# A change to a kernel

A Trainium2 kernel in Tile. Each change is traced through the code before it is run; then its result is given, and at the end why.

## The inputs

From the reference program:

~~~python
D_MODEL = 2048
BATCH = 1
SEQ = 512
DEPTH = 1
ATTN_HEAD_DIM = 64
D_ATTN = D_MODEL // 2
N_ATTN_HEADS = D_ATTN // ATTN_HEAD_DIM
ROT_DIM = ATTN_HEAD_DIM // 4
ROPE_THETA = 500000.0
DILATED_PATTERNS = ((128, 1), (512, 4), (2048, 16))
ATTN_BLOCK = 128
SSM_HEAD_DIM = 64
D_SSM = D_MODEL // 2
N_SSM_HEADS = D_SSM // SSM_HEAD_DIM
SSM_GROUPS = 4
SSM_STATE = 128
CONV_WIDTH = 4
SSD_CHUNK = 128
D_CONV = D_SSM + 2 * SSM_GROUPS * SSM_STATE
DT_MIN = 1e-3
DT_MAX = 1e-1
D_MIX = D_ATTN + D_SSM
D_IN = 3 * D_ATTN + D_SSM + D_CONV + N_SSM_HEADS
N_MEM = 256
N_CROSS_HEADS = 4
CROSS_HEAD_DIM = 128
D_CROSS = N_CROSS_HEADS * CROSS_HEAD_DIM
D_FF = 4 * D_MODEL
EPS = 1e-6
kernel_name = "hymba_ssd_dilated_attn_memxattn_sqrelu"
_drawn_inputs = setup_inputs
def setup_inputs(seed: int = 0) -> dict:
    key = jax.random.key(seed)
    ks = jax.random.split(key, 26)
    f32 = jnp.float32
    def nrm(k, shape, scale):
        return jax.random.normal(k, shape, f32) * scale
    def gain(k, shape):
        return 1.0 + 0.02 * jax.random.normal(k, shape, f32)
    dt0 = jnp.exp(jax.random.uniform(ks[9], (DEPTH, N_SSM_HEADS), f32, math.log(DT_MIN), math.log(DT_MAX)))
    return {
        "x": nrm(ks[0], (BATCH, SEQ, D_MODEL), 1.0),
        "mem": nrm(ks[1], (BATCH, N_MEM, D_MODEL), 1.0),
        "positions": jnp.broadcast_to(jnp.arange(SEQ, dtype=jnp.int32), (BATCH, SEQ)),
        "g_mix": gain(ks[2], (DEPTH, D_MODEL)),
        "w_in": nrm(ks[3], (DEPTH, D_MODEL, D_IN), D_MODEL ** -0.5),
        "g_q": gain(ks[4], (DEPTH, ATTN_HEAD_DIM)),
        "g_k": gain(ks[5], (DEPTH, ATTN_HEAD_DIM)),
        "g_attn_out": gain(ks[6], (DEPTH, D_ATTN)),
        "conv_w": nrm(ks[7], (DEPTH, CONV_WIDTH, D_CONV), CONV_WIDTH ** -0.5),
        "conv_b": nrm(ks[8], (DEPTH, D_CONV), 0.02),
        "dt_bias": dt0 + jnp.log(-jnp.expm1(-dt0)),
        "a_log": jnp.log(jax.random.uniform(ks[10], (DEPTH, N_SSM_HEADS), f32, 1.0, 16.0)),
        "d_skip": 1.0 + 0.1 * jax.random.normal(ks[11], (DEPTH, N_SSM_HEADS), f32),
        "g_ssm_out": gain(ks[12], (DEPTH, D_SSM)),
        "w_out": nrm(ks[13], (DEPTH, D_MIX, D_MODEL), D_MIX ** -0.5),
        "g_cross": gain(ks[14], (DEPTH, D_MODEL)),
        "g_mem": gain(ks[15], (DEPTH, D_MODEL)),
        "w_cq": nrm(ks[16], (DEPTH, D_MODEL, D_CROSS), D_MODEL ** -0.5),
        "w_ckv": nrm(ks[17], (DEPTH, D_MODEL, 2 * D_CROSS), D_MODEL ** -0.5),
        "g_cq": gain(ks[18], (DEPTH, CROSS_HEAD_DIM)),
        "g_ck": gain(ks[19], (DEPTH, CROSS_HEAD_DIM)),
        "w_co": nrm(ks[20], (DEPTH, D_CROSS, D_MODEL), D_CROSS ** -0.5),
        "g_mlp": gain(ks[21], (DEPTH, D_MODEL)),
        "w_up": nrm(ks[22], (DEPTH, D_MODEL, D_FF), D_MODEL ** -0.5),
        "w_down": nrm(ks[23], (DEPTH, D_FF, D_MODEL), D_FF ** -0.5),
    }
def setup_inputs(seed=0):
    import zlib
    import numpy as np
    out = dict(_drawn_inputs(seed))
    spreads = {}
    factors = {'g_q': 5.86,
     'g_k': 5.041,
     'g_attn_out': 5.111,
     'conv_b': 3.896,
     'g_ssm_out': 5.409,
     'g_cross': 8.0,
     'g_mem': 8.0,
     'g_cq': 8.0,
     'g_ck': 8.0,
     'g_mlp': 10.027}
    for name, (base, spread) in spreads.items():
        noise = np.random.default_rng([zlib.crc32(name.encode()), seed]).standard_normal(out[name].shape)
        drawn = base * np.exp(spread * noise) if base else spread * noise
        out[name] = jnp.asarray(drawn.astype(out[name].dtype))
    for name, factor in factors.items():
        out[name] = (out[name] * factor).astype(out[name].dtype)
    return out
~~~

## The kernel

This version passes the check below. Parts that the changes do not touch are left out, as marked.

~~~python
from contextlib import ExitStack
import numpy as np
import concourse.bass as bass
import concourse.tile as tile
from concourse import mybir
from concourse._compat import with_exitstack
F32 = mybir.dt.float32
F32R = mybir.dt.float32r
I32 = mybir.dt.int32
AF = mybir.ActivationFunctionType
OP = mybir.AluOpType
AX = mybir.AxisListType
S = 512
D = 2048
NT = 4
NK = 16
NH = 16
FF = 8192
FCH = 1024
EPS = 1e-6
MAGIC = 12582912.0
TWO_PI = 2.0 * np.pi
C_COL, C_ID, C_TRI, C_FREQ, C_SEL, C_ROW, C_MASK = 0, 192, 320, 448, 456, 472, 640
# ... lines 24 to 26 left out
def pack_vectors(inputs):
# ... lines 28 to 38 left out
    for name in ("g_q", "g_k", "dt_bias", "a_log"):
        n = inputs[name].shape[1]
        c[:, o:o + n] = inputs[name]
        o += n
    c[:, C_ID:C_ID + 128] = np.eye(128, dtype=np.float32)
    for col, dblk in enumerate((3, 2, 1, 0)):
        dist = dblk * 128 + i[:, None] - i[None, :]
        n = (((dist >= 0) & (dist <= 128)).astype(np.float64)
             + ((dist >= 0) & (dist % 4 == 0)) + ((dist >= 0) & (dist % 16 == 0)))
        c[:, C_MASK + col * 128:C_MASK + (col + 1) * 128] = np.where(n > 0, -np.log(np.maximum(n, 1)), 1e30)
    c[:, C_TRI:C_TRI + 128] = i[:, None] <= i[None, :]
    c[:, C_FREQ:C_FREQ + 8] = (500000.0 ** (-2.0 * np.arange(8) / 16.0)).astype(np.float32)
    c[:32, C_SEL:C_SEL + 16] = np.concatenate([np.eye(16), np.eye(16)])
    return c
def pack_rows(w, n):
    k, m = w.shape
    return np.ascontiguousarray(w.reshape(k // 256, 2, 128, m // n, n).transpose(3, 0, 2, 1, 4))
# ... lines 56 to 61 stand in the diff
    return {
        "vec": pack_vectors(inputs),
        "x": np.ascontiguousarray(inputs["x"][0]),
        "xT": np.ascontiguousarray(inputs["x"][0].T),
        "memT": np.ascontiguousarray(inputs["mem"][0].T.reshape(8, 2, 128, 256).transpose(0, 2, 1, 3)),
        "pos": np.ascontiguousarray(inputs["positions"][0].reshape(4, 128).T),
        "wqk": pack_rows(w[:, :2048], 512),
        "wv0": pack_rows(v[:, :320], 320),
        "wv1": pack_rows(v[:, 320:640], 320),
        "wv2": pack_rows(v[:, 640:], 400),
        "wzx": pack_cols(w[:, 3072:6144]),
        "wout": pack_rows(inputs["w_out"][0], 512),
# ... lines 74 to 95 stand in the diff
        return pp.tile([128, 512], F32, name=tag, tag=tag, bufs=MMB if tag == "mm" else 8 - MMB)
    def h3(ap, a):
        return ap.rearrange("p (a b) -> p a b", a=a)
    act.preload_act_table_set("natural_log_exp_and_others")
    cst = cp.tile([128, C_COLS], F32, name="cst")
    nc.sync.dma_start(cst[:, :C_ID], vec[:, :C_ID])
    ident = cst[:, C_ID:C_ID + 128]
    nmask = cst[:, C_MASK:C_MASK + 512]
# ... lines 104 to 109 stand in the diff
    for name, n in COL_VECTORS + (("w0", 16), ("w1", 16), ("w2", 16), ("w3", 16), ("d_skip", 8)):
        cols[name] = cst[:, o:o + n]
        o += n
    c_mix, c_cross, c_mem, c_mlp = (cols[n] for n in ("g_mix", "g_cross", "g_mem", "g_mlp"))
    c_attn, c_ssm, c_ck, c_cb, dsk = (cols[n] for n in ("g_attn_out", "g_ssm_out", "g_ck", "conv_b", "d_skip"))
# ... lines 115 to 117 left out
    def rsqrt(dst, ssq, n):
        w = ssq.shape[1]
        v, y, t = small(w, "v"), small(w, "y"), small(w, "t")
        dve.tensor_scalar(v, ssq, 1.0 / n, EPS, op0=OP.mult, op1=OP.add)
        act.activation(y, v, AF.Ln)
        act.activation(y, y, AF.Exp, scale=-0.5)
        dve.tensor_tensor(t, y, y, OP.mult)
        dve.scalar_tensor_tensor(t, t, -0.5, v, op0=OP.mult, op1=OP.mult)
        dve.scalar_tensor_tensor(dst, t, 1.5, y, op0=OP.add, op1=OP.mult)
# ... lines 127 to 130 left out
        act.activation(y, y, AF.Exp, scale=-0.5)
# ... lines 132 to 135 left out
    def split(src, w=512):
        hi, lo = big(F32R), big(F32R)
        act.activation(hi[:, :w], src, AF.Copy)
        dve.tensor_tensor(lo[:, :w], src, hi[:, :w].bitcast(F32), OP.subtract)
        return hi, lo
    def split_scaled(ps, col, w=512):
        hi, lo = big(F32R), big(F32R)
        act.activation(hi[:, :w], ps, AF.Copy, scale=col)
        dve.scalar_tensor_tensor(lo[:, :w], ps, col, hi[:, :w].bitcast(F32), op0=OP.mult, op1=OP.subtract)
        return hi, lo
    def load(src):
        a, n = src.shape[1], src.shape[2]
        raw = wp.tile([128, 1024], F32, name="wr", tag="wr", bufs=WR)[:, :a * n]
# ... lines 149 to 159 stand in the diff
        pe.matmul(ps, l[0], r[1], start=False, stop=False)
        pe.matmul(ps, l[1], r[0], start=False, stop=stop)
    def gemm_rows(acts, w, nt=NT, ahead=(), hooks=None):
        n, nk = w.shape[3], 2 * w.shape[0]
        ps = [bank("mm") for _ in range(nt)]
# ... lines 165 to 171 stand in the diff
                for t in range(nt):
                    ts = slice(t * 128, t * 128 + 128)
                    mm3(ps[t][:, :n], (acts[k + kk][0][:, ts], acts[k + kk][1][:, ts]),
                        (wh[:, kk, :], wl[:, kk, :]), k + kk == 0, k + kk == nk - 1)
        return ps
    def gemm_cols(acts, w):
        ps = bank("mm")
        nk = len(acts)
        for k in range(0, nk, 8):
            wh, wl = weights(w[k // 8])
            for kk in range(8):
                mm3(ps, (wh[:, kk, :], wl[:, kk, :]), acts[k + kk], k + kk == 0, k + kk == nk - 1)
        return ps
    def transposes(dst, srcs):
        for i, src in enumerate(srcs):
            pe.transpose(dst[:, i * 128:i * 128 + src.shape[0]], src, ident)
    def token_sums(sq, nt):
        p, s = bank(), small(nt, "ts")
        for t in range(nt):
# ... lines 191 to 212 stand in the diff
            act.activation(xt_raw[d], xt_raw[d], AF.Square)
            if d:
                dve.tensor_tensor(xt_raw[0], xt_raw[0], xt_raw[d], OP.add)
        for step in rope_steps[i]:
            step()
        if i == 6:
            act.activation(aneg, aneg, AF.Exp)
# ... lines 220 to 230 stand in the diff
    cqs = cp.tile([128, 1], F32, name="cqs")
    freq = cst[:, C_FREQ:C_FREQ + 8]
    ang, red, jk, sn, cs, zz = (small(32, n) for n in ("ang", "red", "jk", "sn", "cs", "zz"))
    def ts(out_, in_, a, b=None, op0=OP.mult, op1=OP.add):
        if b is None:
            return lambda: dve.tensor_scalar(out_, in_, a, None, op0=op0)
        return lambda: dve.tensor_scalar(out_, in_, a, b, op0=op0, op1=op1)
    def stt(out_, in0, sc, in1, op0=OP.mult, op1=OP.add):
        return lambda: dve.scalar_tensor_tensor(out_, in0, sc, in1, op0=op0, op1=op1)
    def tt(out_, in0, in1, op=OP.mult):
        return lambda: dve.tensor_tensor(out_, in0, in1, op)
    def cpy(out_, in_):
        return lambda: dve.tensor_copy(out_, in_)
    r_ = [ts(cqs, cols["g_cq"], 128.0 ** -0.5), ts(gq_b, gq_b, -(64.0 ** -0.5)), cpy(pos_f, pos_i),
# ... lines 245 to 253 left out
    p1 = 6.28125
    p2 = float(np.round((TWO_PI - p1) * 2.0 ** 21) / 2.0 ** 21)
    p3 = float(TWO_PI - p1 - p2)
    r_ += [stt(ang, jk, -pc, ang) for pc in (p1, p2, p3)]
    r_ += [ts(ang, ang, 0.25), tt(zz, ang, ang), ts(sn, zz, 1.0 / 362880.0)]
    r_ += [stt(sn, sn, cf, zz, OP.add, OP.mult) for cf in (-1.0 / 5040.0, 1.0 / 120.0, -1.0 / 6.0)]
    r_ += [stt(sn, sn, 1.0, ang, OP.add, OP.mult), ts(cs, zz, -1.0 / 3628800.0)]
    r_ += [stt(cs, cs, cf, zz, OP.add, OP.mult) for cf in (1.0 / 40320.0, -1.0 / 720.0, 1.0 / 24.0, -0.5)]
    r_ += [ts(cs, cs, 1.0, op0=OP.add)]
    for _ in range(2):
        r_ += [tt(zz, sn, sn), stt(sn, sn, 2.0, cs, OP.mult, OP.mult), ts(cs, zz, -2.0, 1.0)]
    r_ += [cpy(rope_c[:, :, i, :], h3(cs, 4)) for i in range(2)]
    r_ += [ts(rope_s[:, :, 0, :], h3(sn, 4), -1.0), cpy(rope_s[:, :, 1, :], h3(sn, 4))]
    n_ = -(-len(r_) // 6)
# ... lines 268 to 287 stand in the diff
            dve.tensor_tensor(q3, q3, g_b[:, None, :].to_broadcast([128, 8, 64]), OP.mult)
            q4 = q3[:, :, 0:16].rearrange("p h (a b) -> p h a b", a=2)
            ta, tb = small(128, "ta"), small(128, "tb")
            ta4 = ta.rearrange("p (h a b) -> p h a b", h=8, a=2)
            tb4 = tb.rearrange("p (h a b) -> p h a b", h=8, a=2)
            dve.tensor_tensor(ta4, q4, rope_c[:, t, None, :, :].to_broadcast([128, 8, 2, 8]), OP.mult)
            for i in range(2):
                dve.tensor_tensor(tb4[:, :, i, :], q4[:, :, 1 - i, :],
                                  rope_s[:, t, None, i, :].to_broadcast([128, 8, 8]), OP.mult)
            dve.tensor_tensor(q4, ta4, tb4, OP.add)
        for j in range(4):
            p = bank()
            transposes(p, [qn[t][:, j * 128:j * 128 + 128] for t in range(NT)])
            o = big()
# ... lines 302 to 310 left out
    for h0, nh, w in ((0, 5, wv0), (5, 5, wv1), (10, 6, wv2)):
        ps = gemm_rows(hT, w[0])
# ... lines 313 to 321 left out
    u, s1, z1, p1t = small(64, "u"), small(64, "s1"), small(64, "z1"), small(64, "p1")
    act.activation(u, dtrf, AF.Abs)
    act.activation(u, u, AF.Exp, scale=-1.0)
# ... lines 325 to 329 left out
    for kk in (17, 15, 13, 11, 9, 7, 5, 3):
        dve.scalar_tensor_tensor(p1t, p1t, 1.0 / kk, z1, op0=OP.add, op1=OP.mult)
    dve.scalar_tensor_tensor(p1t, p1t, 1.0, s1, op0=OP.add, op1=OP.mult)
# ... lines 333 to 359 left out
    O = []
    def attention(j):
        PT = {}
        for a in range(2):
            hs = slice(64 * a, 64 * a + 64)
            nmx, den = small(4, "nmx"), small(4, "den")
            P = []
            for t in range(NT):
# ... lines 368 to 374 left out
                act.activation(b[:, :n], b[:, :n], AF.Exp, scale=-1.0, bias=nmx[:, t:t + 1],
                               accum_out=den[:, t:t + 1])
            rd = small(4, "rd")
# ... lines 378 to 403 left out
        act.activation(e, src, AF.Exp, scale=-1.0)
        act.activation(e, e, AF.Ln, bias=onec)
        act.activation(e, e, AF.Exp, scale=-1.0)
        return e
    def conv(ps, ci):
        b, r_ = big(), big()
        dve.tensor_tensor(r_, ps, rb, OP.mult)
        act.activation(b, r_, AF.Identity, bias=c_cb[:, ci:ci + 1], scale=c_cw[3][:, ci:ci + 1])
        for s in range(1, 4):
            dve.scalar_tensor_tensor(b[:, s:], r_[:, :512 - s], c_cw[3 - s][:, ci:ci + 1], b[:, s:],
                                     op0=OP.mult, op1=OP.add)
# ... lines 415 to 417 left out
    BT, CT, BS, CB = {}, {}, {}, {}
    for j in range(8):
        attention(j)
        g = j // 2
        if j % 2 == 0:
# ... lines 423 to 428 stand in the diff
        BS[g] = big()
        act.activation(BS[g][:, :384], p[:, :384], AF.Copy)
        p = bank()
        for c in range(4):
            cs_ = slice(c * 128, c * 128 + 128)
            pe.matmul(p[:, cs_], BT[g][:, cs_], CT[g][:, cs_], start=True, stop=True)
        CB[g] = big()
        dve.tensor_tensor(h3(CB[g], 4), h3(p, 4), tri[:, None, :].to_broadcast([128, 4, 128]), OP.mult)
    def norm_cols(tiles, cols_, n):
        acc = None
        for b in tiles:
            q = big()
            act.activation(q, b, AF.Square)
            if acc is None:
                acc = q
            else:
                dve.tensor_tensor(acc, acc, q, OP.add)
        p = bank()
        pe.matmul(p, ones, acc, start=True, stop=True)
        r = rsqrt_bank(p, n)
# ... lines 449 to 454 stand in the diff
        zt = big()
        dve.tensor_tensor(zt, zp, rb, OP.mult)
        e = silu_gate(zt)
# ... lines 458 to 464 stand in the diff
        dve.tensor_tensor(v4(xdd[:, :384], 3), v4(p[:, :384], 3),
                          ddt[:, 0:3, 2 * j:2 * j + 2, None].to_broadcast([128, 3, 2, 64]), OP.mult)
        st = bank()
# ... lines 468 to 474 stand in the diff
                o = c * 128 + a * 64
                dve.scalar_tensor_tensor(H[:, o:o + 64], H[:, o - 128:o - 64], cdec[:, c, 2 * j + a:2 * j + a + 1],
                                         st[:, o:o + 64], op0=OP.mult, op1=OP.add)
        Wt, Ce = [], []
        for a in range(2):
# ... lines 480 to 489 stand in the diff
                    act.activation(w[:, cs_], bc[:, cs_], AF.Relu, bias=acs[:, c, h:h + 1], scale=-1.0)
                else:
                    dve.tensor_scalar(w[:, cs_], bc[:, cs_], acs[:, c, h:h + 1], 0.0, op0=OP.subtract, op1=OP.min)
            act.activation(w, w, AF.Exp, scale=-1.0 if a == 0 else 1.0)
            dve.tensor_tensor(w, w, CB[g], OP.mult)
            Wt.append(w)
            Ce.append(ce)
        y = bank()
        for c in range(4):
            cs_ = slice(c * 128, c * 128 + 128)
            for a in range(2):
                o = c * 128 + a * 64
                pe.matmul(y[64 * a:64 * a + 64, cs_], xd[:, o:o + 64], Wt[a][:, cs_], start=True, stop=c == 0)
            for a in range(2):
                o = c * 128 + a * 64
                if c:
                    pe.matmul(y[64 * a:64 * a + 64, cs_], H[:, o - 128:o - 64], Ce[a][:, cs_], start=False, stop=True)
        dve.scalar_tensor_tensor(xt, xt, dsk[:, j:j + 1], y, op0=OP.mult, op1=OP.add)
        dve.tensor_tensor(xt, xt, zt, OP.mult)
        return xt
    Y = []
    prev = None
    for j in range(9):
        if j < 8:
            xt = conv(gemm_cols(hT, wzx[8 + j]), j)
            zp = gemm_cols(hT, wzx[j])
        if prev:
            Y.append(ssd(j - 1, *prev))
            if j % 2 == 0:
# ... lines 519 to 632 stand in the diff
            transposes(p, [P[h, t][:, m * 128:m * 128 + 128] for t in range(NT)])
            b = big()
            if m:
                act.activation(b, p, AF.Copy)
# ... lines 637 to 679 stand in the diff
    import concourse.bacc as _bacc
    from concourse.bass_utils import run_bass_kernel_spmd as _run
    nc = _bacc.Bacc("TRN2", target_bir_lowering=False, num_devices=1)
    arrays, args = {}, []
    packed = pack({k: np.asarray(v) for k, v in inputs.items()})
    for name in _ARRAYS:
        a = packed[name]
        arrays[f"in_{name}_dram"] = a
        args.append(nc.dram_tensor(f"in_{name}_dram", a.shape, mybir.dt.from_np(a.dtype), kind="ExternalInput").ap())
    args.append(nc.dram_tensor("out_0_dram", (1, S, D), F32, kind="ExternalOutput").ap())
# ... lines 690 to 693 left out
~~~

## The check

Each version is built for the chip and then run in the instruction-level simulator with its race detector on. The run must end, and the outputs must be finite and agree with the reference within bounds. A version can fail by a data race, a semaphore race, a deadlock, NaN or inf, wrong values, a read of memory that it has not written, or a refusal by the build. The simulator fills memory that was never written with NaN and refuses most reads of bytes that still belong to an earlier tile. Tile gives a tile its slot at its first write; tiles of one tag take their slots in the order in which the code first writes them, while other ready work may be reordered; a deadlock over slots is found when the kernel is built.

## Change 1, to the kernel above

~~~diff
--- before.py
+++ after.py
@@ -56,6 +56,10 @@
 def pack_cols(w):
     k, m = w.shape
     return np.ascontiguousarray(w.reshape(k // 1024, 8, 128, m // 128, 128).transpose(3, 0, 2, 1, 4))
+def pack_up(w):
+    k, m = w.shape
+    t = w.reshape(k // 512, 2, 2, 128, m // 256, 2, 128).transpose(4, 0, 3, 5, 2, 1, 6)
+    return np.ascontiguousarray(np.stack([t[:, :, :, 1, 0], t[:, :, :, 0, 0], t[:, :, :, 0, 1], t[:, :, :, 1, 1]], axis=3))
 def pack(inputs):
     w = inputs["w_in"][0]
     v = np.concatenate([w[:, 2048:3072], w[:, 6144:6160]], axis=1)
@@ -74,22 +78,27 @@
         "wcq": pack_rows(inputs["w_cq"][0], 512),
         "wckv": pack_rows(inputs["w_ckv"][0], 512),
         "wco": pack_rows(inputs["w_co"][0], 512),
-        "wup": pack_cols(inputs["w_up"][0]),
+        "wup": pack_up(inputs["w_up"][0]),
         "wdown": pack_rows(inputs["w_down"][0], 512),
     }
 @with_exitstack
 def tile_layer(ctx, tc, vec, x, xT, memT_d, pos, wqk, wv0, wv1, wv2, wzx, wout, wcq, wckv, wco, wup, wdown,
-               out):
+               out, dump=None):
     nc = tc.nc
     act, dve, pe = nc.scalar, nc.vector, nc.tensor
     out = out[0]
     cp = ctx.enter_context(tc.tile_pool(name="cp", bufs=1))
     wp = ctx.enter_context(tc.tile_pool(name="wp", bufs=2))
-    bp = ctx.enter_context(tc.tile_pool(name="bp", bufs=NBUF))
+    dp = ctx.enter_context(tc.tile_pool(name="dp", bufs=1, space=bass.MemoryType.DRAM))
     sp = ctx.enter_context(tc.tile_pool(name="sp", bufs=4))
     pp = ctx.enter_context(tc.tile_pool(name="pp", bufs=8, space=bass.MemoryType.PSUM))
+    bp = ctx.enter_context(tc.tile_pool(name="bp", bufs=NBUF))
+    mixer = ExitStack()
+    bq = mixer.enter_context(tc.tile_pool(name="bq", bufs=NBUFQ))
     def big(dtype=F32):
         return bp.tile([128, 512], dtype, name="b", tag="b")
+    def scratch():
+        return bq.tile([128, 512], F32, name="q", tag="q")
     def small(w, name="s"):
         return sp.tile([128, w], F32, name=name, tag=f"s{w}", bufs=4 if w > 32 else 12)
     def bank(tag="aux"):
@@ -104,6 +113,8 @@
     tri = cst[:, C_TRI:C_TRI + 128]
     ones = cp.tile([128, 128], F32, name="ones")
     nc.gpsimd.memset(ones, 1.0)
+    for _ in range(WARM):
+        pe.matmul(bank()[:, :128], ones, ones, start=True, stop=True)
     onec = cp.tile([128, 1], F32, name="onec")
     nc.gpsimd.memset(onec, 1.0)
     cols, o = {}, C_COL
@@ -149,11 +160,12 @@
         nc.sync.dma_start(h3(raw, a), src)
         return raw, a, a * n
     def weights(src):
-        raw, a, n = src if isinstance(src, tuple) else load(src)
-        hi = wp.tile([128, 1024], F32R, name="wh", tag="wh", bufs=WH)[:, :n]
-        lo = wp.tile([128, 1024], F32R, name="wl", tag="wl", bufs=WH)[:, :n]
-        act.activation(hi, raw, AF.Copy)
-        dve.tensor_tensor(lo, raw, hi.bitcast(F32), OP.subtract)
+        with tc.high_priority(PRI):
+            raw, a, n = src if isinstance(src, tuple) else load(src)
+            hi = wp.tile([128, 1024], F32R, name="wh", tag="wh", bufs=WH)[:, :n]
+            lo = wp.tile([128, 1024], F32R, name="wl", tag="wl", bufs=WH)[:, :n]
+            act.activation(hi, raw, AF.Copy)
+            dve.tensor_tensor(lo, raw, hi.bitcast(F32), OP.subtract)
         return h3(hi, a), h3(lo, a)
     def mm3(ps, l, r, start, stop):
         pe.matmul(ps, l[0], r[0], start=start, stop=False)
@@ -165,7 +177,8 @@
         for k in range(0, nk, 2):
             if hooks:
                 hooks[0](k // 2)
-            wh, wl = weights(ahead[k // 2] if k // 2 < len(ahead) else w[k // 2])
+            ahd = ahead[k // 2] if k // 2 < len(ahead) else w[k // 2]
+            wh, wl = ahd if isinstance(ahd, tuple) and len(ahd) == 2 else weights(ahd)
             if hooks:
                 hooks[1](k // 2)
             for kk in range(2):
@@ -191,22 +204,35 @@
             pe.matmul(p[:, t:t + 1], sq[:, t * 128:t * 128 + 128], onec, start=True, stop=True)
         dve.tensor_copy(s, p[:, :nt])
         return s
-    xt_raw, ahead = [], []
+    xt_raw, ahead, ahead_1 = [], [], []
+    pos_i = cp.tile([128, 4], I32, name="pos_i")
+    first = wp.tile([128, 1024], F32, name="wr", tag="wr", bufs=WR)
+    ahead.append((first, 2, 1024))
     for d in range(NK):
         xt_raw.append(big())
         nc.sync.dma_start(xt_raw[d], xT[d * 128:d * 128 + 128, :])
-        if d % 4 == 1 and d < 12:
-            ahead.append(load(wqk[0, d // 4]))
+        if d < 2:
+            nc.sync.dma_start(first[:, d * 512:d * 512 + 512], wqk[0, 0, :, d])
+        elif d in (3, 5, 10, 13):
+            ahead.append(load(wqk[0, len(ahead)]))
         if d == 3:
+            nc.sync.dma_start(pos_i, pos)
             nc.sync.dma_start(cst[:, C_ID:], vec[:, C_ID:])
-    pos_i = cp.tile([128, 4], I32, name="pos_i")
-    nc.sync.dma_start(pos_i, pos)
     hT = []
     rx = cp.tile([128, 4], F32, name="rx")
+    rx2 = cp.tile([128, 4], F32, name="rx2")
     rb = cp.tile([128, 512], F32, name="rb")
     def split_h(i):
+        if i == 0:
+            hi = wp.tile([128, 1024], F32R, name="wh", tag="wh", bufs=WH)
+            lo = wp.tile([128, 1024], F32R, name="wl", tag="wl", bufs=WH)
+            ahead[0] = h3(hi, 2), h3(lo, 2)
         for d in range(2 * i, 2 * i + 2):
             hT.append(split_scaled(xt_raw[d], c_mix[:, d:d + 1]))
+            if i == 0:
+                w = slice(d * 512, d * 512 + 512)
+                act.activation(hi[:, w], first[:, w], AF.Copy)
+                dve.tensor_tensor(lo[:, w], first[:, w], hi[:, w].bitcast(F32), OP.subtract)
     sel = cp.tile([32, 16], F32R, name="sel")
     def first_chunk(i):
         for d in range(2 * i, 2 * i + 2):
@@ -220,11 +246,14 @@
             dve.tensor_scalar(aneg, aneg, -1.0, None, op0=OP.mult)
             dve.tensor_copy(sel, cst[0:32, C_SEL:C_SEL + 16])
         if i == 7:
-            rsqrt(rx, token_sums(xt_raw[0], NT), D)
-            p = bank()
-            for t in range(NT):
-                pe.transpose(p[:, t * 128:t * 128 + 128], rx[:, t:t + 1].to_broadcast([128, 128]), ident)
-            dve.tensor_copy(rb, p)
+            ahead_1.append(weights(wqk[1, 0]))
+    def token_norm():
+        rsqrt(rx, token_sums(xt_raw[0], NT), D)
+        dve.tensor_tensor(rx2, rx, rx, OP.mult)
+        p = bank()
+        for t in range(NT):
+            pe.transpose(p[:, t * 128:t * 128 + 128], rx[:, t:t + 1].to_broadcast([128, 128]), ident)
+        dve.tensor_copy(rb, p)
     pos_f = cp.tile([128, 4], F32, name="pos_f")
     rope_c = cp.tile([128, 4, 2, 8], F32, name="rope_c")
     rope_s = cp.tile([128, 4, 2, 8], F32, name="rope_s")
@@ -268,20 +297,24 @@
     rope_steps = [[], *(r_[i * n_:(i + 1) * n_] for i in range(6)), []]
     def qk_chunk(i, g_b, dst):
         if i:
-            ps = gemm_rows(hT, wqk[i])
+            ps = gemm_rows(hT, wqk[i], ahead=ahead_1 if i == 1 else ())
         else:
             with tc.manual_schedule():
                 ps = gemm_rows(hT, wqk[0], ahead=ahead, hooks=(split_h, first_chunk))
+            token_norm()
         sq = small(32, "sqh")
         qn = []
         for t in range(NT):
             q, b = big(), big()
             qn.append(q)
-            act.activation(q, ps[t], AF.Copy, scale=rx[:, t:t + 1])
+            act.activation(q, ps[t], AF.Copy)
             act.activation(b, q, AF.Square)
             dve.tensor_reduce(sq[:, t * 8:t * 8 + 8], h3(b, 8), AX.X, OP.add)
         rs = small(32, "rs")
+        rxb = rx[:, :, None].to_broadcast([128, 4, 8])
+        dve.tensor_tensor(h3(sq, 4), h3(sq, 4), rx2[:, :, None].to_broadcast([128, 4, 8]), OP.mult)
         rsqrt(rs, sq, 64)
+        dve.tensor_tensor(h3(rs, 4), h3(rs, 4), rxb, OP.mult)
         for t in range(NT):
             q3 = h3(qn[t], 8)
             dve.tensor_tensor(q3, q3, rs[:, t * 8:t * 8 + 8, None].to_broadcast([128, 8, 64]), OP.mult)
@@ -423,6 +456,7 @@
             BT[g] = conv(gemm_cols(hT, wzx[16 + g]), 8 + g)
         else:
             CT[g] = conv(gemm_cols(hT, wzx[20 + g]), 12 + g)
+    if dump: dump("O", O)
     for g in range(4):
         p = bank()
         transposes(p, [BT[g][:, c * 128:c * 128 + 128] for c in range(3)])
@@ -449,6 +483,7 @@
         for i, b in enumerate(tiles):
             dve.scalar_tensor_tensor(b, b, cols_[:, i:i + 1], r, op0=OP.mult, op1=OP.mult)
     norm_cols(O, c_attn, 1024)
+    if dump: dump("On", O)
     cat = [split(b) for b in O]
     def ssd(j, xt, zp):
         g = j // 2
@@ -458,7 +493,7 @@
         dve.tensor_tensor(zt, zt, e, OP.mult)
         p = bank()
         transposes(p, [xt[:, c * 128:c * 128 + 128] for c in range(4)])
-        xd, xdd = big(), big()
+        xd, xdd = scratch(), scratch()
         def v4(ap, n=4):
             return ap.rearrange("p (c h d) -> p c h d", c=n, h=2)
         dve.tensor_tensor(v4(xd), v4(p), dt[:, :, 2 * j:2 * j + 2, None].to_broadcast([128, 4, 2, 64]), OP.mult)
@@ -468,7 +503,7 @@
         for c in range(3):
             cs_ = slice(c * 128, c * 128 + 128)
             pe.matmul(st[:, cs_], BS[g][:, cs_], xdd[:, cs_], start=True, stop=True)
-        H = big()
+        H = scratch()
         act.activation(H[:, :128], st[:, :128], AF.Copy)
         for c in range(1, 3):
             for a in range(2):
@@ -480,10 +515,10 @@
             h = 2 * j + a
             bc = bank()
             pe.matmul(bc, sel[:, h:h + 1].to_broadcast([32, 128]), acsT, start=True, stop=True)
-            ce = big()
+            ce = scratch()
             act.activation(ce[:, 128:], bc[:, 128:], AF.Exp)
             dve.tensor_tensor(ce[:, 128:], ce[:, 128:], CT[g][:, 128:], OP.mult)
-            w = big()
+            w = scratch()
             for c in range(4):
                 cs_ = slice(c * 128, c * 128 + 128)
                 if a == 0:
@@ -519,114 +554,139 @@
                 g = (j - 1) // 2
                 norm_cols(Y[2 * g:2 * g + 2], c_ssm[:, 2 * g:2 * g + 2], 256)
         prev = (xt, zp)
+    if dump: dump("Yn", Y)
+    mixer.close()
+    wq = ctx.enter_context(tc.tile_pool(name="wq", bufs=WQ, reuse_waits="tile"))
     xres = {}
     ss2 = cp.tile([128, 16], F32, name="ss2")
     ss3 = cp.tile([128, 16], F32, name="ss3")
-    def residual_T(n, ss_, cols_, dst):
-        for t in range(NT):
-            q = big()
-            act.activation(q, xres[t, n], AF.Square, accum_out=ss_[:, 4 * t + n:4 * t + n + 1])
-        for i in range(4):
-            d = 4 * n + i
-            p = bank()
-            transposes(p, [xres[t, n][:, i * 128:i * 128 + 128] for t in range(NT)])
-            dst.append(split_scaled(p, cols_[:, d:d + 1]))
+    x2d = dp.tile([4, 4, 128, 512], F32, name="x2d")
+    x3d = dp.tile([4, 4, 128, 512], F32, name="x3d")
+    def residual(b, ps, t, n, ss_, dst):
+        q = big()
+        dve.tensor_tensor(b, b, ps, OP.add)
+        act.activation(q, b, AF.Square, accum_out=ss_[:, 4 * t + n:4 * t + n + 1])
+        act.dma_start(dst[t, n], b)
     cat += [split(b) for b in Y]
     x2T = []
     for n in range(4):
+        xr = []
         for t in range(NT):
-            xres[t, n] = big()
-            nc.sync.dma_start(xres[t, n], x[t * 128:t * 128 + 128, n * 512:n * 512 + 512])
+            xr.append(big())
+            nc.sync.dma_start(xr[t], x[t * 128:t * 128 + 128, n * 512:n * 512 + 512])
         ps = gemm_rows(cat, wout[n])
         for t in range(NT):
-            dve.tensor_tensor(xres[t, n], xres[t, n], ps[t], OP.add)
-        residual_T(n, ss2, c_cross, x2T)
+            residual(xr[t], ps[t], t, n, ss2, x2d)
+        for i in range(4):
+            p = bank()
+            transposes(p, [xr[t][:, i * 128:i * 128 + 128] for t in range(NT)])
+            x2T.append(split_scaled(p, c_cross[:, 4 * n + i:4 * n + i + 1]))
+        if dump: dump("x2_%d" % n, xr)
     def row_rstd(ss_):
-        s4, r = small(4, "s4"), cp.tile([128, 4], F32, name="rr", tag="rr", bufs=2)
+        s4, r, v = small(4, "s4"), cp.tile([128, 4], F32, name="rr", tag="rr", bufs=2), cp.tile([128, 4], F32, name="rv", tag="rv", bufs=2)
         dve.tensor_reduce(s4, h3(ss_, 4), AX.X, OP.add)
         rsqrt(r, s4, D)
-        return r
-    r2 = row_rstd(ss2)
-    ps = gemm_rows(x2T, wcq[0])
-    memT, msq = [], None
-    for d in range(0, NK, 2):
+        dve.tensor_scalar(v, s4, 1.0 / D, EPS, op0=OP.mult, op1=OP.add)
+        return r, v
+    def split_to(hi, lo, src):
+        act.activation(hi, src, AF.Copy)
+        dve.tensor_tensor(lo, src, hi.bitcast(F32), OP.subtract)
+    H0, H1 = slice(0, 256), slice(256, 512)
+    order = [wcq[0, 0]]
+    for k in range(8):
+        order += [wcq[0, k + 1] if k < 7 else wckv[0, 0], wco[k // 2, k % 2]]
+    order += [wckv[0, k] for k in range(1, 8)] + [wckv[1, k] for k in range(8)]
+    raws, wts, cow = [], [], []
+    def fetch():
+        if len(raws) < len(order):
+            raws.append(load(order[len(raws)]))
+    def take():
+        p = len(wts) + len(cow) // 2
+        if p == len(order):
+            return
+        if p % 2 or p > 16 or p == 0:
+            wts.append(weights(raws[p]))
+        else:
+            cow.extend(split(raws[p][0][:, i * 512:i * 512 + 512]) for i in range(2))
+        fetch()
+    def mms(ps, acts, i, k, nk):
+        wh, wl = wts[i]
+        for kk in range(2):
+            for t in range(len(ps)):
+                ts = slice(t * 128, t * 128 + 128)
+                mm3(ps[t], (acts[2 * k + kk][0][:, ts], acts[2 * k + kk][1][:, ts]), (wh[:, kk, :], wl[:, kk, :]),
+                    k + kk == 0, 2 * k + kk == 2 * nk - 1)
+    for _ in range(3):
+        fetch()
+    take()
+    r2, v2 = row_rstd(ss2)
+    memT, msq = [], []
+    def mem_unit(k):
         b = big()
-        nc.gpsimd.dma_start(h3(b, 2), memT_d[d // 2])
-        for i in range(2):
-            memT.append(split_scaled(b[:, 256 * i:256 * i + 256], c_mem[:, d + i:d + i + 1], 256))
+        nc.gpsimd.dma_start(h3(b, 2), memT_d[k])
+        mh, ml = big(F32R), big(F32R)
+        for i, m in enumerate((H0, H1)):
+            g = c_mem[:, 2 * k + i:2 * k + i + 1]
+            act.activation(mh[:, m], b[:, m], AF.Copy, scale=g)
+            dve.scalar_tensor_tensor(ml[:, m], b[:, m], g, mh[:, m].bitcast(F32), op0=OP.mult, op1=OP.subtract)
+            memT.append((mh[:, m], ml[:, m]))
         act.activation(b, b, AF.Square)
-        if msq is None:
-            msq = b
+        if k:
+            dve.tensor_tensor(msq[0], msq[0], b, OP.add)
         else:
-            dve.tensor_tensor(msq, msq, b, OP.add)
-    dve.tensor_tensor(msq[:, :256], msq[:, :256], msq[:, 256:], OP.add)
+            msq.append(b)
     rm = cp.tile([128, 2], F32, name="rm")
-    rsqrt(rm, token_sums(msq, 2), D)
-    def head_norm(src, nt):
-        sq = small(4 * nt, "hq")
-        for t in range(nt):
+    def mem_rstd():
+        rsqrt(rm, token_sums(msq[0], 2), D)
+    def rows_out(ps, r):
+        o = []
+        for t in range(len(ps)):
+            o.append(big())
+            act.activation(o[t], ps[t], AF.Copy, scale=r[:, t:t + 1])
+        return o
+    def head_sums(src):
+        sq = small(4 * len(src), "hq")
+        for t in range(len(src)):
             q = big()
             act.activation(q, src[t], AF.Square)
             dve.tensor_reduce(sq[:, 4 * t:4 * t + 4], h3(q, 4), AX.X, OP.add)
-        r = small(4 * nt, "hr")
+        return sq
+    def head_rstd(sq):
+        r = small(sq.shape[1], "hr")
         rsqrt(r, sq, 128)
-        for t in range(nt):
+        return r
+    def head_scale(src, r, ts_):
+        for t in ts_:
             dve.tensor_tensor(h3(src[t], 4), h3(src[t], 4),
                               r[:, 4 * t:4 * t + 4, None].to_broadcast([128, 4, 128]), OP.mult)
-    qc = []
-    for t in range(NT):
+    def head_T(src, h, col):
+        p = bank()
+        transposes(p, [b[:, h * 128:h * 128 + 128] for b in src])
+        o, n = big(), len(src) * 128
+        act.activation(o[:, :n], p[:, :n], AF.Copy, scale=col)
+        return o
+    P, qcT, kcT = {}, [], []
+    def scores(h, tp):
+        s = bank()
+        for i in range(2):
+            t = 2 * tp + i
+            pe.matmul(s[:, 256 * i:256 * i + 256], qcT[h][:, t * 128:t * 128 + 128], kcT[h][:, :256],
+                      start=True, stop=True)
+        nm, den = small(2, "nm"), small(2, "dn")
+        dve.tensor_reduce(nm, h3(s, 2), AX.X, OP.max, negate=True)
         b = big()
-        act.activation(b, ps[t], AF.Copy, scale=r2[:, t:t + 1])
-        qc.append(b)
-    head_norm(qc, NT)
-    qcT = []
-    for h in range(4):
-        p = bank()
-        transposes(p, [qc[t][:, h * 128:h * 128 + 128] for t in range(NT)])
-        b = big()
-        act.activation(b, p, AF.Copy, scale=cqs)
-        qcT.append(b)
-    psk = gemm_rows(memT, wckv[0], 2)
-    kc = []
-    for m in range(2):
-        b = big()
-        act.activation(b, psk[m], AF.Copy, scale=rm[:, m:m + 1])
-        kc.append(b)
-    head_norm(kc, 2)
-    kcT = []
-    for h in range(4):
-        p = bank()
-        transposes(p, [kc[m][:, h * 128:h * 128 + 128] for m in range(2)])
-        b = big()
-        act.activation(b[:, :256], p[:, :256], AF.Copy, scale=c_ck)
-        kcT.append(b)
-    P = {}
-    for h in range(4):
-        for tp in range(2):
-            s = bank()
-            for i in range(2):
-                t = 2 * tp + i
-                pe.matmul(s[:, 256 * i:256 * i + 256], qcT[h][:, t * 128:t * 128 + 128], kcT[h][:, :256],
-                          start=True, stop=True)
-            nm, den, rd = small(2, "nm"), small(2, "dn"), small(2, "rdc")
-            dve.tensor_reduce(nm, h3(s, 2), AX.X, OP.max, negate=True)
-            b = big()
-            for i in range(2):
-                act.activation(b[:, 256 * i:256 * i + 256], s[:, 256 * i:256 * i + 256], AF.Exp,
-                               bias=nm[:, i:i + 1], accum_out=den[:, i:i + 1])
-            dve.reciprocal(rd, den)
-            for i in range(2):
-                dve.tensor_scalar(b[:, 256 * i:256 * i + 256], b[:, 256 * i:256 * i + 256], rd[:, i:i + 1], None,
-                                  op0=OP.mult)
-                P[h, 2 * tp + i] = b[:, 256 * i:256 * i + 256]
-    psv = gemm_rows(memT, wckv[1], 2)
-    vc = []
-    for m in range(2):
-        b = big()
-        act.activation(b, psv[m], AF.Copy, scale=rm[:, m:m + 1])
-        vc.append(b)
-    OcT = []
-    for h in range(4):
+        for i in range(2):
+            act.activation(b[:, 256 * i:256 * i + 256], s[:, 256 * i:256 * i + 256], AF.Exp,
+                           bias=nm[:, i:i + 1], accum_out=den[:, i:i + 1])
+            P[h, 2 * tp + i] = b[:, 256 * i:256 * i + 256]
+        return h, tp, den
+    def normalize(h, tp, den):
+        rd = small(2, "rdc")
+        dve.reciprocal(rd, den)
+        for i in range(2):
+            p = P[h, 2 * tp + i]
+            dve.tensor_scalar(p, p, rd[:, i:i + 1], None, op0=OP.mult)
+    def probs_T(h):
         pt = []
         for m in range(2):
             p = bank()
@@ -637,43 +697,239 @@
             else:
                 dve.tensor_copy(b, p)
             pt.append(b)
-        p = bank()
+        return pt
+    def weighted(h, pt, vc):
+        p = bank("mm")
         for m in range(2):
             pe.matmul(p, vc[m][:, h * 128:h * 128 + 128], pt[m], start=m == 0, stop=m == 1)
-        OcT.append(split(p))
-    x3T = []
-    for n in range(4):
-        ps = gemm_rows(OcT, wco[n])
+        return split(p)
+    XF = []
+    def forms_T(n, xr):
+        for j in range(4):
+            p = bank("aux" if n % 2 else "mm")
+            transposes(p, [xr[t][:, j * 128:j * 128 + 128] for t in range(NT)])
+            xc = big()
+            act.activation(xc, p, AF.Copy, scale=c_mlp[:, 4 * n + j:4 * n + j + 1])
+            yield xc
+    def forms(xa, xb, hl, half):
+        f1, f2 = big(), big()
+        dve.tensor_tensor(f1[:, H0], xa[:, H1], xa[:, H0], OP.subtract)
+        dve.tensor_tensor(f1[:, H1], xb[:, H1], f1[:, H0], OP.subtract)
+        dve.tensor_tensor(f2[:, H0], xb[:, H1], xa[:, H1], OP.subtract)
+        dve.tensor_tensor(f2[:, H1], xb[:, H0], f1[:, H1], OP.subtract)
+        out_ = [tuple(a[:, half] for a in hl)]
+        split_to(*out_[0], xa[:, H0])
+        for src in (xb, f1, f2):
+            hl_ = split(src)
+            out_ += [tuple(a[:, H] for a in hl_) for H in (H0, H1)]
+        XF.append(out_)
+    def load_rows(n):
+        xr = []
         for t in range(NT):
-            dve.tensor_tensor(xres[t, n], xres[t, n], ps[t], OP.add)
-        residual_T(n, ss3, c_mlp, x3T)
-    r3 = row_rstd(ss3)
-    r3q = cp.tile([128, 4], F32, name="r3q")
-    dve.tensor_tensor(r3q, r3, r3, OP.mult)
-    def up(f):
-        res = []
+            xr.append(big())
+            nc.gpsimd.dma_start(xr[t], x2d[t, n])
+        return xr
+    def third_out(n, xr, ps):
+        xs = []
+        for t in range(NT):
+            dve.tensor_tensor(xr[t], xr[t], ps[t], OP.add)
+            xs.append(big())
+            act.activation(xs[t], xr[t], AF.Copy, scale=r2[:, t:t + 1])
+            act.dma_start(x3d[t, n], xr[t])
+        if dump: dump("x3_%d" % n, xr)
+        return xs
+    def third_sums(n, xr):
+        q = big()
+        for t in range(NT):
+            act.activation(q, xr[t], AF.Square, accum_out=ss3[:, 4 * t + n:4 * t + n + 1])
+    prods = ((0, 0, 0, H0), (1, 1, 0, H1), (2, 6, 1, H0), (3, 3, 1, H1), (4, 4, 2, H0), (5, 5, 2, H1), (6, 2, 3, H0))
+    adr = [dp.tile([128, 512], F32, name=f"a{f}") for f in range(FF // 128)]
+    def up_weights(f, q):
+        raw = wp.tile([128, 1024], F32, name="wr", tag="wr", bufs=WR)
+        nc.sync.dma_start(raw, wup[f, q].rearrange("p a b c -> p (a b c)"))
+        return f, q, raw
+    def up_forms(w):
+        f, q, raw = w
+        w21, w11, w12, w22 = (raw[:, 256 * i:256 * i + 256] for i in range(4))
+        hi = wp.tile([128, 1024], F32R, name="wh", tag="wh", bufs=WH)
+        sw = wq.tile([128, 1024], F32, name="sw", tag="sw")
+        shi = wq.tile([128, 1024], F32R, name="sh", tag="sh")
+        act.activation(hi[:, :768], raw[:, 256:], AF.Copy)
+        s1, s2, s3, s4 = (sw[:, 256 * i:256 * i + 256] for i in range(4))
+        dve.tensor_tensor(s1, w21, w22, OP.add)
+        dve.tensor_tensor(s2, s1, w11, OP.subtract)
+        dve.tensor_tensor(s3, w11, w21, OP.subtract)
+        dve.tensor_tensor(s4, w12, s2, OP.subtract)
+        act.activation(shi, sw, AF.Copy)
+        lo = wp.tile([128, 1024], F32R, name="wl", tag="wl", bufs=WH)
+        slo = wq.tile([128, 1024], F32R, name="sl", tag="sl")
+        dve.tensor_tensor(lo[:, :768], raw[:, 256:], hi[:, :768].bitcast(F32), OP.subtract)
+        dve.tensor_tensor(slo, sw, shi.bitcast(F32), OP.subtract)
+        wf = [tuple(h3(a[:, 256 * i:256 * i + 256], 2) for a in (hi, lo)) for i in range(3)]
+        return wf + [tuple(h3(a[:, 256 * i:256 * i + 256], 2) for a in (shi, slo)) for i in range(4)]
+    def up_bank(f):
+        return [bank("aux" if f % 2 else "mm") for _ in range(4)]
+    def up_products(ps, q, d, wf):
+        for wi, xi, b, H in prods:
+            w, xf = wf[wi], XF[2 * q + d][xi]
+            st, sp_ = q == 0 and d == 0 and H is H0, q == 3 and d == 1
+            pe.matmul(ps[b][:, H], w[0][:, d], xf[0], start=st, stop=False, skip_group_check=True)
+            pe.matmul(ps[b][:, H], w[0][:, d], xf[1], start=False, stop=False, skip_group_check=True)
+            pe.matmul(ps[b][:, H], w[1][:, d], xf[0], start=False, stop=sp_, skip_group_check=True)
+    def up_out(f, ps):
+        p1, p2, p4, p5, p6, p7, p3 = (ps[b][:, H] for _, _, b, H in prods)
+        s, u, oa, ob = big(), big(), big(), big()
+        act.activation(s[:, H0], p1, AF.Copy)
+        dve.tensor_tensor(oa[:, H0], p2, s[:, H0], OP.add)
+        dve.tensor_tensor(u[:, H0], p6, s[:, H0], OP.add)
+        dve.tensor_tensor(u[:, H1], p7, u[:, H0], OP.add)
+        dve.tensor_tensor(s[:, H1], p5, u[:, H0], OP.add)
+        dve.tensor_tensor(ob[:, H1], p5, u[:, H1], OP.add)
+        dve.tensor_tensor(ob[:, H0], p4, u[:, H1], OP.add)
+        dve.tensor_tensor(oa[:, H1], p3, s[:, H1], OP.add)
+        for i, o in enumerate((oa, ob)):
+            act.activation(o, o, AF.Relu)
+            act.activation(o, o, AF.Square)
+            act.dma_start(adr[2 * f + i], o)
+    c2 = cp.tile([128, 4], F32, name="c2")
+    uw, uf = [], []
+    with tc.manual_schedule():
+        ps = [bank("mm") for _ in range(NT)]
+        for k in range(8):
+            take()
+            mem_unit(k)
+            take()
+            mms(ps, x2T, k, k, 8)
+        psk = [bank() for _ in range(2)]
+        for k in range(8):
+            take()
+            if k == 0:
+                dve.tensor_tensor(msq[0][:, H0], msq[0][:, H0], msq[0][:, H1], OP.add)
+                qc = rows_out(ps, r2)
+            if k == 1:
+                sq = head_sums(qc)
+            if k == 2:
+                rq = head_rstd(sq)
+            if k in (3, 4):
+                head_scale(qc, rq, (2 * k - 6, 2 * k - 5))
+            if k == 5:
+                mem_rstd()
+            if k > 5:
+                qcT += [head_T(qc, h, cqs) for h in (2 * k - 12, 2 * k - 11)]
+            mms(psk, memT, 8 + k, k, 8)
+        pend = []
+        psv = [bank("mm") for _ in range(2)]
+        for k in range(8):
+            take()
+            if k == 0:
+                kc = rows_out(psk, rm)
+                sq = head_sums(kc)
+            if k == 1:
+                head_scale(kc, head_rstd(sq), range(2))
+                xr = [load_rows(0)]
+            if k == 3:
+                kcT += [head_T(kc, h, c_ck) for h in range(4)]
+            if k >= 4:
+                for tp in range(2):
+                    e = scores(k - 4, tp)
+                    if pend:
+                        normalize(*pend.pop())
+                    pend.append(e)
+            mms(psv, memT, 16 + k, k, 8)
+        normalize(*pend.pop())
+        vc = rows_out(psv, rm)
+        pt = [probs_T(0), probs_T(1)]
+        OcT = []
+        for h in range(4):
+            OcT.append(weighted(h, pt[h], vc))
+            if h < 2:
+                pt.append(probs_T(h + 2))
+        xr.append(load_rows(1))
+        uw += [up_weights(0, 0), up_weights(0, 1), up_weights(0, 2)]
+        def co(n, ps, k):
+            for t in range(NT):
+                mm3(ps[t], tuple(a[:, t * 128:t * 128 + 128] for a in OcT[k]), cow[4 * n + k], k == 0, k == 3)
+        for n in range(4):
+            ps = [bank("aux" if n % 2 else "mm") for _ in range(NT)]
+            co(n, ps, 0)
+            if n == 0:
+                uf += [up_forms(w) for w in uw[:2]]
+            elif n == 1:
+                uf.append(up_forms(uw[2]))
+            if n in (1, 3):
+                co(n, ps, 1)
+            if n:
+                xc = list(forms_T(n - 1, xs))
+                hl = big(F32R), big(F32R)
+                forms(xc[0], xc[1], hl, H0)
+                third_sums(n - 1, xr[n - 1])
+            if n in (1, 2):
+                xr.append(load_rows(n + 1))
+            if n in (0, 2):
+                co(n, ps, 1)
+            co(n, ps, 2)
+            if n > 1:
+                forms(xc[2], xc[3], hl, H1)
+            co(n, ps, 3)
+            xs = third_out(n, xr[n], ps)
+            if n == 1:
+                forms(xc[2], xc[3], hl, H1)
+        uw.append(up_weights(0, 3))
+        pu = up_bank(0)
+        for d in range(2):
+            up_products(pu, 0, d, uf[0])
+        xc = list(forms_T(3, xs))
+        hl = big(F32R), big(F32R)
+        forms(xc[0], xc[1], hl, H0)
+        third_sums(3, xr[3])
+        for d in range(2):
+            up_products(pu, 1, d, uf[1])
+        uf.append(up_forms(uw[3]))
+        forms(xc[2], xc[3], hl, H1)
+        for q in (2, 3):
+            for d in range(2):
+                up_products(pu, q, d, uf[q])
+    up_out(0, pu)
+    r3, _ = row_rstd(ss3)
+    dve.tensor_tensor(c2, r3, r3, OP.mult)
+    dve.tensor_tensor(c2, c2, v2, OP.mult)
+    for f in range(1, FF // 256):
+        ps = up_bank(f)
+        for q in range(4):
+            wf = up_forms(up_weights(f, q))
+            for d in range(2):
+                up_products(ps, q, d, wf)
+        up_out(f, ps)
+    acc = {}
+    for f in range(FF // FCH):
+        aT = []
         for i in range(FCH // 128):
-            ps = gemm_cols(x3T, wup[f * FCH // 128 + i])
-            b = big()
-            act.activation(b, ps, AF.Relu)
-            dve.scalar_tensor_tensor(b, ps, 0.0, b, op0=OP.max, op1=OP.mult)
-            res.append(split(b))
-        return res
-    def down(f, aT):
+            H = slice(i % 2 * 512, i % 2 * 512 + 512)
+            if f or i >= 4:
+                b, hi, lo = big(), big(F32R), big(F32R)
+            else:
+                if i % 2 == 0:
+                    wide = [wq.tile([128, 1024], dt_, name=n, tag=n) for n, dt_ in (("sw", F32), ("sh", F32R), ("sl", F32R))]
+                b, hi, lo = (w[:, H] for w in wide)
+            nc.sync.dma_start(b, adr[f * FCH // 128 + i])
+            split_to(hi, lo, b)
+            aT.append((hi, lo))
         for n in range(4):
+            if f == 0:
+                for t in range(NT):
+                    acc[t, n] = big()
+                    nc.sync.dma_start(acc[t, n], x3d[t, n])
             ps = gemm_rows(aT, wdown[n, f * FCH // 256:(f + 1) * FCH // 256])
             for t in range(NT):
-                dve.scalar_tensor_tensor(xres[t, n], ps[t], r3q[:, t:t + 1], xres[t, n], op0=OP.mult, op1=OP.add)
+                dve.scalar_tensor_tensor(acc[t, n], ps[t], c2[:, t:t + 1], acc[t, n], op0=OP.mult, op1=OP.add)
                 if f == FF // FCH - 1:
-                    nc.sync.dma_start(out[t * 128:t * 128 + 128, n * 512:n * 512 + 512], xres[t, n])
-    cur = up(0)
-    for f in range(FF // FCH):
-        nxt = up(f + 1) if f + 1 < FF // FCH else None
-        down(f, cur)
-        cur = nxt
-NBUF = 80
-WR, WH = 3, 2
+                    nc.sync.dma_start(out[t * 128:t * 128 + 128, n * 512:n * 512 + 512], acc[t, n])
+NBUF = 68
+NBUFQ = 12
+WR, WH, WQ = 3, 2, 2
 MMB = 4
+WARM = 12
+PRI = 100
 _ARRAYS = ("vec", "x", "xT", "memT", "pos", "wqk", "wv0", "wv1", "wv2", "wzx", "wout", "wcq", "wckv", "wco",
            "wup", "wdown")
 def kernel(**inputs):
~~~

### Trace

1. Hunks in order.
 - `pack_up`: new layout of `wup`, four quadrants stacked.
 - Pools: `dp` in DRAM, `bq` (12 × 2 KiB) inside `mixer`; `bp` goes from 80 to 68.
 - `WARM` matmuls into `bank()`.
 - `weights` gets a priority block.
 - `gemm_rows` accepts ready (hi, lo) pairs.
 - First loads: `first`, four `load` calls, `pos_i` moved, `split_h(0)` fills wh/wl, `ahead_1`, `token_norm`, `rx2`.
 - `qk_chunk`: norm folded into `rs`.
 - `ssd`: five tiles move to `scratch()`.
 - After the mixer: `wq` (tags sw, sh, sl, two slots each), `x2d`/`x3d`, the take/fetch queue, a manual-schedule block, seven-product up projection, DRAM-staged activations, down projection.
 - Constants: `WR, WH, WQ = 3, 2, 2`.

2. Space. Before, `bp` took 80 × 2 = 160 KiB. Now 68 × 2 + 12 × 2 = 160 KiB, and after `mixer.close()` `wq` takes 3 tags × 2 × 4 = 24 KiB in place of the 24 KiB of `bq`. Growth is a few 16-byte `cp` tiles. The full sum is not formed because lines are left out, but growth is small.

3. The first chunk. Could `ahead[0]` be read before it is replaced? `hooks[0](0)` runs `split_h(0)`, which assigns `ahead[0] = h3(hi, 2), h3(lo, 2)`; `ahd` is read after it, and `len(ahd) == 2` skips `weights`. The wr tag holds `first` and the loads at d = 3 and 5 in three slots. The load at d = 10 needs `first` released, which needs xT rows 0 and 1 and the first part of `cst`, all queued earlier. The load at d = 13 needs chunk 1 converted, which needs rows 2 and 3. No cycle appears there. `ahead_1` allocates wh at i = 7, when chunk 7 holds one slot and chunk 6's matmuls are already issued: two slots suffice.

4. `qk_chunk`. Unscaled q gives sq; times rx² it is the scaled sum, `rsqrt`, then times rx. That equals the earlier product rx · rsqrt(mean + EPS). Values agree.

5. The queue. `order` has 1 + 16 + 15 = 32 entries. p = 0 is a weight; p = 1 is wcq[0,1]; p = 2 is wco[0,0] and goes to `cow`; p = 15 is wckv[0,0]; p = 16 is wco[3,1]; p = 17 on are weights. `wts` ends at 24 and `cow` at 16, so `cow[4 * n + k]` matches. Wr: three fetched ahead, one freed per take. Wh/wl: in the first loop, trip k makes `wts[k+1]` before `mms(..., k, ...)`, so at most two pairs are live; trip 7 makes wts[8]. The second loop's trip 0 makes wts[9] and uses wts[8]. In the third loop trip 0 makes wts[17] and uses wts[16]; trip 7 finds p = 32 and returns. Each time exactly two slots.

6. Big tiles, 68 slots. First loop, trip 7: x2T 4, cow 32, memT 16, msq 1 and b: about 54. At n = 3 of the output loop: XF 28, cow 8, OcT 8, xr 8, xc 4, hl 2, forms 8 gives 66. It fits, narrowly.

7. PSUM groups in `up_products`. Bank 0 gets start on H0 at q = 0, d = 0, and H1 is written with start=False afterwards. The Trainium skill's page on PSUM says that `first_mm` clears the bits of the whole bank and that a matmul without it overwrites where the bit is clear. The first H1 matmul comes after the H0 start in `prods` for banks 0, 1 and 2; bank 3 has H0 only. Sound.

8. The slots of wh, wl, sw, sh and sl in the output loop. How many `up_forms` results are live at once? Each call takes one wh, one wl and one each of sw, sh, sl. `sh`, `sl`, `wh` and `wl` are kept until the matmuls of `up_products` for that q. Trip n = 0: `uf += [up_forms(w) for w in uw[:2]]` takes both wh slots and both sh slots; the preceding wts are finished by `mms(psv, ...)`. Trip n = 1: `uf.append(up_forms(uw[2]))` writes a third `hi` through `act.activation(hi[:, :768], raw[:, 256:], AF.Copy)`. With `WH = 2` it needs the slot of uf[0] or uf[1].

9. Who releases uf[0]? Its only readers are `up_products(pu, 0, d, uf[0])`, placed after the whole `for n in range(4)` loop. uf[1] is read later still. So the activation waits for matmuls that stand later in the code.

10. Can those matmuls run while the activation waits? They read `XF[0]` and `XF[1]`, which come from `forms_T(0, xs)` and `forms(...)`. In `forms_T` the copy `act.activation(xc, p, AF.Copy, ...)` is on ScalarE and follows the blocked activation of trip n = 1. The page on PSUM in the Trainium skill calls ScalarE's queue strict FIFO. The region is under `with tc.manual_schedule():`, whose use here points to code order being kept. Then ScalarE waits for TensorE, and TensorE's products wait for XF[0] from ScalarE. A cycle.

11. Could reordering escape it? Only if the scheduler lifted the later `forms_T` copies over the blocked one. The tag order alone does not force the cycle: no big tile is taken by the blocked form. The escape rests on what the manual block allows, which the printed lines do not define. Its name and the careful interleaving of takes argue against lifting. The fourth form, `uf.append(up_forms(uw[3]))`, comes after the products of uf[0] and uf[1], in keeping with two slots; the third does not keep it.

12. Remaining places. `up_out` reconstructs with s[H0] = P1, oa[H0] = P1 + P2, u = P1 + P6, then + P7, + P5, matching the Winograd scheme. `c2` = r3² · v2 puts back the scale, since XF carries r2 and the residual goes unscaled: the squared activation carries r2², and v2 = 1/r2² cancels it. `x3d`, `adr` are pool tiles, so their reads follow their writes by Tile's tracking. Reading wide sw/sh/sl tiles in the down phase follows the last forms. No other fault is found.

13. Weighing: the decisive place is the third live `up_forms` result against two slots in a block kept in code order. The cycle would be found at build, before any value is computed. The forecast is a deadlock over the wh/wq slots; the residual doubt is reordering inside the manual block.

Verdict before the run: it deadlocks (chance of passing: 13 in 100).

### Result

The version deadlocked.

~~~text
DeadlockException: Deadlock detected!
Tile wr_8995 (needed by I-8996, InstDMACopy from kernel.py::749) is waiting for a slot of tag 'wr' (without tag= or offset=, a tile's tag is its name) of pool 'wp' (bufs=3); all of that tag's slots are held by wr_8083, wr_8637, wr_8938.
Tile wh_8195 (needed by I-8198, InstActivation from kernel.py::757) is waiting for a slot of tag 'wh' (without tag= or offset=, a tile's tag is its name) of pool 'wp' (bufs=2); all of that tag's slots are held by wh_8101, wh_8114.
Tile mm_8343 (needed by I-8347, InstMatmult from kernel.py::171) is waiting for a slot of tag 'mm' (without tag= or offset=, a tile's tag is its name) of pool 'pp' (bufs=4); all of that tag's slots are held by mm_8220, mm_8227, mm_8234, mm_8241.
If the tiles on a line above must be live at the same time, raise bufs= for their tag or give some of them another tag.
  line 946, in kernel: with tile.TileContext(nc) as tc:
~~~

## Trying a fix

Steps 8 to 10 found it: wh_8195 is the third form, from `uw[2]`; wh_8101 and wh_8114 are `uf[0]` and `uf[1]`. The mm_8343 and wr_8995 lines follow from the stalled ScalarE. The third form belongs after the products that release `uf[0]`.

~~~diff
--- before.py
+++ after.py
@@ -855,6 +855,4 @@
             if n == 0:
                 uf += [up_forms(w) for w in uw[:2]]
-            elif n == 1:
-                uf.append(up_forms(uw[2]))
             if n in (1, 3):
                 co(n, ps, 1)
@@ -879,4 +877,5 @@
         for d in range(2):
             up_products(pu, 0, d, uf[0])
+        uf.append(up_forms(uw[2]))
         xc = list(forms_T(3, xs))
         hl = big(F32R), big(F32R)
~~~

The products of `uf[0]` need `XF[0]` and `XF[1]`, which no longer stand behind the third form, so its slots come free; `uf[3]` then follows `uf[1]`. No memory is added. `uw[3]` takes the wr slot of a converted `uw` tile, and big tiles peak near 66 of 68. What remains is a later fault that the deadlock hid, in the seven products or the staging through DRAM. Chance of passing: 88 in 100.

The patched version passed the check.

The run confirms the move: the third form now follows the products of `uf[0]`. It was not run on a chip. The patch cures the fault for the check, giving up converting `uw[2]` during the output loop and holding its raw slot longer. The code shows no other place to mend; `uf[3]` already follows the products of `uf[1]`. "near 66 of 68" rests on step 6; at that place a recount gives 58. That place is not the peak: after the loop, 42 tiles of `XF`, 4 of `xr[3]`, 4 of `xc`, 2 of `hl` and 8 of `forms` give 60, which also fits.

## Why change 1 failed

The deciding rule comes from the code and is confirmed by the message: in a block kept in code order, three live `up_forms` results cannot share two slots when the products that free the oldest depend on ScalarE copies placed after the third. Before the change, `gemm_cols` called `weights` and used each pair in its matmuls before the next call, so no pair was kept ahead.

On a chip. The build stops while the instructions are being ordered, so no program exists and nothing reaches a chip.

The trace in hindsight. The forecast was right, and by the right cause. Steps 8 to 10 decided it.

Step 9 is false in "Its only readers are": `dve.tensor_tensor(lo[:, :768], ..., hi[:, :768].bitcast(F32), ...)` also reads the hi tile. It runs earlier, so the cycle stands.

Step 5 overstates "Each time exactly two slots": in the last trip `take()` returns at p = 32 and only wts[23] is left to use.

Step 6 counts too high at n = 3. There `co(n, ps, 0)` and `co(n, ps, 1)` stand before the transposes of `forms_T`, so four of the eight `cow` tiles and four of the eight `OcT` tiles are free before the forms are written. The sum is then 58, and it still fits; the patched version passed with `NBUF = 68` unchanged.

Steps 10 and 11 guessed at the manual block; the result shows that the ScalarE copies were not lifted over the blocked activation. The message names `wh`, `wr` and `mm`, and none of the `wq` tags of step 13.

To carry over. When tiles are made ahead of their use inside a block kept in code order, count the live ones against `bufs` at each new call. Where the call must wait for a slot, check that neither the instruction freeing that slot nor anything it depends on stands after the call on an engine that the call holds up.
